# A change to a kernel

A Trainium2 kernel in raw Bass. Each change is traced through the code before it is run; then its result is given, and at the end why.

## The inputs

From the reference program:

~~~python
D_MODEL = 1024
BATCH = 1
SEQ = 256
DEPTH = 2
HEAD_DIM = 64
DIL_PAIRS = ((128, 1), (512, 4), (2048, 16))
N_DIL_GROUPS = len(DIL_PAIRS)
DIL_HEADS_PER_GROUP = 4
DIL_HEADS = N_DIL_GROUPS * DIL_HEADS_PER_GROUP
SB_HEADS = 4
DIL_WIDTH = DIL_HEADS * HEAD_DIM
SB_WIDTH = SB_HEADS * HEAD_DIM
DIL_OUT_WIDTH = DIL_HEADS_PER_GROUP * HEAD_DIM
N_BRANCHES = 2
IN_COLS = 3 * DIL_WIDTH + 3 * SB_WIDTH + N_BRANCHES * D_MODEL
D_FF = 2816
CONV_WIDTH = 3
ROPE_THETA = 500000.0
ROPE_DIM = HEAD_DIM // 4
Q_BLOCK = 128
NORM_EPS = 1e-5
MAX_POS_OFFSET = 4096
MASK_VALUE = -1e30
CHUNK = 64
N_MEM = 256
EPS = 1e-6
NEG_INF = -1e30
H_A = 8
DH_A = 64
D_LAT = 128
H_IDX = 8
DH_IDX = 64
TOPK_MAX = 256
H_B = 4
DH_B = 64
H_C = 16
H_C_KV = 2
G_C = H_C // H_C_KV
DH_C = 64
WINDOW = 128
WIN_CHUNKS = WINDOW // CHUNK
BAND = (WIN_CHUNKS + 1) * CHUNK
H_X = 4
DH_X = 64
D_FF_2 = 4 * D_MODEL
N_BUCKETS = 32
MAX_DIST = 1024
H_BIAS = H_A + H_B + H_C
N_EVEN = (DEPTH + 1) // 2
N_ODD = DEPTH // 2
def setup_inputs(seed=0):
    out = dict(first_inputs(seed))
    for name, value in second_inputs(seed + 1).items():
        if name != "x":
            out[name + "_2"] = value
    return out
def setup_inputs(seed=0):
    import zlib
    import numpy as np
    out = dict(_drawn_inputs(seed))
    spreads = {}
    factors = {'od_sinks_2': 8.0}
    for name, (base, spread) in spreads.items():
        noise = np.random.default_rng([zlib.crc32(name.encode()), seed]).standard_normal(out[name].shape)
        drawn = base * np.exp(spread * noise) if base else spread * noise
        out[name] = __import__('jax').numpy.asarray(drawn.astype(out[name].dtype))
    for name, factor in factors.items():
        out[name] = (out[name] * factor).astype(out[name].dtype)
    return out
~~~

## The kernel

This version passes the check below. Parts that the changes do not touch are left out, as marked.

~~~python
from contextlib import ExitStack
import concourse.bass as bass
import numpy as np
from concourse import mybir
F32 = mybir.dt.float32
F32R = mybir.dt.float32r
BF16 = mybir.dt.bfloat16
I32 = mybir.dt.int32
ALU = mybir.AluOpType
ACT = mybir.ActivationFunctionType
AX = mybir.AxisListType
P = 128
TT = 2
SEQ = TT * P
D = 1024
KD = D // P
DEPTH = 2
HD = 64
# ... lines 19 to 60 left out
SCALE = HD ** -0.5
EPS1, EPS2 = 1e-5, 1e-6
# ... lines 63 to 74 left out
BAND_SKEW = 16
BAND_LOADS = P // BAND_SKEW
BAND_W = 512
PITCH = 512
# ... lines 79 to 112 left out
        self.groups = {}
        self.by_number = []
# ... lines 115 to 127 left out
        self.groups[key] = len(self.by_number)
        self.by_number.append((mode, self.n_act, self.n_dve))
def build_network(nc, a, out):
    plan = Plan()
# ... lines 132 to 200 left out
        for tt in range(TT):
            plan.group(("ox", l, tt), "split")
        plan.job(("wo", l), tall(a["xa_wo_2"][l], 0, 2))
        for tt in range(TT):
# ... lines 205 to 223 left out
    NORM = {k: i for i, k in enumerate(norms)}
    GAIN_ROWS = 19
    FINAL_ROW = GAIN_ROWS - 1
    GAINS_AT = 8 * (FF1 // P)
    gain_row = {}
# ... lines 229 to 233 left out
    with ExitStack() as ctx:
        def sb(name, shape, dt=F32):
            return ctx.enter_context(nc.sbuf_tensor(name, shape, dt))
        def sem(name):
            return ctx.enter_context(nc.semaphore(name))
# ... lines 239 to 244 left out
        ahi, alo = act2[:, :, 0, :], act2[:, :, 1, :]
        mhi = sb("mhi", [P, KD, SEQ], F32R)
        mlo = sb("mlo", [P, KD, SEQ], F32R)
# ... lines 248 to 254 left out
        gains = sb("gains", [P, KD, GAIN_ROWS])
        conv = sb("conv", [P, FF1 // P, 8])
        ss = sb("ss", [P, len(norms), 4])
# ... lines 258 to 266 left out
        ps = ctx.enter_context(nc.psum_tensor("ps", [P, 8, 512], F32))
        band_dram = nc.dram_tensor("band", [NBIAS, BAND_SKEW * (PITCH + 1) + PITCH], F32, kind="Internal").ap()
# ... lines 269 to 286 left out
        junk_act = work[:, 0:2048].rearrange("p (i n) -> p i n", i=4)
# ... lines 288 to 327 left out
        hi_done = sem("hi_done")
        lo_done = sem("lo_done")
        lo_pool = sem("lo_pool")
# ... lines 331 to 336 stand in the diff
        x_ready = sem("x_ready")
        ss_ready = sem("ss_ready")
        rstd_ready = sem("rstd_ready")
        power_set = sem("power_set")
        mean_ready = sem("mean_ready")
# ... lines 342 to 533 left out
        for key in [k for l in range(DEPTH) for k in (("mix", l), ("ffn", l))] + [("final", 0)] + \
# ... lines 535 to 537 left out
        def x_count(what, l=0):
            return x_after[what, l]
        by_columns = [k for l in range(DEPTH) for k in (("pa", l), ("down", l, NFB - 1))]
        by_columns += [("w2", l, NMB - 1) for l in range(DEPTH)]
        def wait_product(eng, key, tt, c=1):
# ... lines 543 to 581 left out
        rs_count, total = {}, 0
# ... lines 583 to 629 left out
        def bank_of(key):
            if key[0] == "qk2" and key[2] in (2, 3):
                return 2
            if key[0] == "qkx" and key[2] == 2:
                return 5
            if key[0] == "ox":
                return key[2]
            if key[0] == "y1" and key[2] == "b":
                return 6
            if key[0] == "o2" and key[1] % 2 and key[2] < 2:
                return (2, 0)[key[2]]
            if key[0] == "o2" and key[1] % 2 == 0 and key[2] >= 2:
                return (6, 2)[key[2] - 2]
            if key[0] == "xm":
                return ((4, 5, 2, 3), (2, 3, 0, 1))[key[2]][key[3]]
            if key[0] == "xx":
                return (4, 5, 0, 1)[key[2]]
            return 4 + plan.groups[key] % 2
# ... lines 648 to 650 left out
            at = (1024, 2560)[g % 2]
            return work[:, at:at + 512]
        def index_banks(key):
            _, _, qt, g = key
            t = qt * (HA // 2) + g
            return bank_of(key), (6, 7, 6, 7, 6, 7, 7, 7)[t]
        def group_ready(eng, key):
            eng.wait_ge(pe_grp, plan.groups[key] + 1)
        @block.sync
        def _(sp):
            sp.dma_start(ident, a["cst"][:, C_ID:C_ID + P]).then_inc(ident_in, 16)
            x_src = a["x"][0].rearrange("(t p) d -> p t d", p=P)
# ... lines 663 to 668 left out
            sp.dma_start(x[:, :, 512:D], x_src[:, :, 512:D]).then_inc(x_rest_in, 16)
            second = plan.chunks[1][2][0][2]
            sp.dma_start(raw[:, 1, 0:h].rearrange("p (k n) -> p k n", k=kh), second[:, 0:kh, :]).then_inc(second_half_in, 16)
            sp.dma_start(raw[:, 1, h:CH].rearrange("p (k n) -> p k n", k=kh), second[:, kh:2 * kh, :]).then_inc(landed[1], 16)
            for n in range(2, NCH):
# ... lines 674 to 690 left out
                for c0, w, src in srcs:
                    sp.dma_start(dst[:, :, c0:c0 + w], src).then_inc(landed[n % RAW], 16)
            out_dst = out[0].rearrange("(t p) d -> p t d", p=P)
            n_ym = x_count("ym", DEPTH - 1)
            sp.wait_ge(x_ready, n_ym - 2)
            sp.dma_start(out_dst[:, 0, :], x[:, 0, :]).then_inc(stored, 16)
            for c in range(2):
                sp.wait_ge(x_ready, n_ym - 1 + c)
# ... lines 699 to 701 left out
        def _(pool):
# ... lines 703 to 705 left out
            def root(key, n_sums, mean=False, src=None, dst=None):
                i = NORM[key]
                n_ss[0] += n_sums
                if mean:
                    n_mean[0] += 1
                    pool.wait_ge(mean_ready, n_mean[0])
                else:
                    pool.wait_ge(ss_ready, n_ss[0])
                src = ss[:, i, 0:TT] if src is None else src
                dst = rstd[:, i, 0:TT] if dst is None else dst
                nc.gpsimd.tensor_tensor(dst, src, small[:, 0, 0:src.shape[-1]], ALU.pow).then_inc(rstd_ready, 1)
            def split_low(m):
                n, h = divmod(m, 2)
                kc, cols, _ = plan.chunks[n]
# ... lines 720 to 729 left out
            def band_load(h0, n, i):
                at = BAND_SKEW * i
                src = bass.AP(band_dram.tensor, h0 * line + P - 1 - at, [[PITCH, BAND_SKEW], [line, n], [1, SEQ]])
# ... lines 733 to 737 left out
            for l in range(DEPTH):
# ... lines 739 to 756 left out
                row = rstd_row.unsqueeze(1).to_broadcast([P, 2, SEQ])
# ... lines 758 to 782 left out
            for l in range(DEPTH):
# ... lines 784 to 800 left out
                else:
                    n_odd = HG * (l // 2)
                    def spread_weights(g):
                        pool.wait_ge(weights_ready, 2 * (l // 2) + g // 2 + 1)
                        if g >= 2:
                            pool.wait_ge(pe_grp, plan.groups["o2", l, g - 2] + 1)
# ... lines 807 to 810 left out
                    for g in range(2):
                        blk = slice(2 * g, 2 * g + 2)
                        pool.wait_ge(heads_hi, n_odd + g + 1)
                        nc.gpsimd.tensor_tensor(mlo[:, blk, :], two(odd_heads_at(g)), mhi[:, blk, :].bitcast(F32), ALU.subtract).then_inc(heads_lo, 1)
                    spread_weights(2)
                    spread_weights(3)
                for k, key in enumerate(("y2", "yx", "ym")):
# ... lines 818 to 823 left out
                    if key == "yx":
                        i = NORM[key, l]
                        for tt in range(TT):
                            root((key, l), 2, True, ss[:, i, tt:tt + 1], rstd[:, i, tt:tt + 1])
                    elif key == "ym" and l == DEPTH - 1:
                        i = NORM[key, l]
                        for tt in range(TT):
                            root((key, l), 2, True, ss[:, i, tt:tt + 1], rstd[:, i, tt:tt + 1])
                        break
                    else:
                        root((key, l), 4, True)
                    pool.wait_ge(x_ready, x_count(key, l))
                    if k < 2:
                        pool.dma_start(gain_b[:], a["norm_g_2"][l, 3 + 2 * k].partition_broadcast(P)).then_inc(gainb_in, 16)
# ... lines 838 to 844 stand in the diff
                kc, cols, _ = plan.chunks[n]
                kh, m = kc // 2, 2 * n + h
                if stream:
                    place = stream["place"]((k0 + (h + 1) * kh - 1) // 2)
                    stream["need"](place)
# ... lines 850 to 922 left out
            def spread_row(key, l):
                pe.wait_ge(rstd_ready, rs_count[key, l])
# ... lines 925 to 928 left out
            def wide_job(key, hi, lo, banks, n=512, stream=None, before={}, ks=(0, KD // 2), middles={}, skip=0):
                ids = plan.jobs[key]
                for j, i in enumerate(ids):
                    for h in range(2):
# ... lines 933 to 936 left out
                        half_chunk(i, h, hi, lo, ks[j], [[(0, n, banks[tt])] for tt in range(TT)], j == 0, j == len(ids) - 1, stream,
                                   middle=middles.get(2 * j + h))
            def column_chunk(n, hi, lo, k0, bank, first, inside=None, last=None):
                for c in range(2):
                    for h in range(2):
                        m = 2 * n + h
                        if c == 0:
                            wait_lo(pe, m)
                        wh, wl = (w[:, m % HL, 512 * c:512 * c + 512] for w in (whi, wlo))
                        for tt in range(TT):
# ... lines 947 to 960 stand in the diff
                for tt in range(TT):
                    for c in range(2):
                        o = ps[:, bank(tt, c), :]
                        for h in range(2):
# ... lines 965 to 968 left out
                            xh, xl = (t[:, k0 + h, tt * P:tt * P + P] for t in (hi, lo))
# ... lines 970 to 991 left out
            def group_bank(key):
                back = 4 if key[0] == "xm" and (key[2] == 0 or key[3] > 1) or key[0] == "xx" and key[2] > 1 else 2
                t = plan.groups[key]
                if t >= back:
                    mode, na, nd = plan.by_number[t - back]
                    if mode == "act":
                        pe.wait_ge(grp_act, na)
                    else:
                        pe.wait_ge(grp_dve, nd)
                return ps[:, bank_of(key), :]
            def turn_blocks(key, srcs):
                bank = group_bank(key)
                for j, src in enumerate(srcs):
                    mm = nc.tensor.transpose(bank[:, j * P:j * P + P], src, ident)
                mm.then_inc(pe_grp, 1)
# ... lines 1007 to 1013 stand in the diff
                        t = turned[0]
                        if t == 0 and spares[0]:
                            spare(spares[0], spares[2])
                        if each:
                            ready(t)
                        elif t % 2 == 0:
                            ready(t // 2)
                        g = gs[t]
                        turn_blocks((tag, l, g), [src[:, tt, (2 * g + b) * P:(2 * g + b + 1) * P] for b in range(2) for tt in range(TT)])
# ... lines 1023 to 1029 stand in the diff
                        waited[0] += 1
                return dict(turn_to=turn_to, need=need, place=gs.index, ahead=ahead)
            def x_half(n):
                return lambda h: pe.wait_ge(x_ready, n - 1 + h)
            def x_quarters(n):
                return lambda g: pe.wait_ge(x_ready, n - 2 + min(g, 2))
            def attention_steps(key):
# ... lines 1037 to 1081 left out
                def column_values(i):
# ... lines 1083 to 1086 left out
                    for b in range(n):
                        for u, d in pair:
                            row = half(d["slot"])
# ... lines 1090 to 1135 left out
            def memory_stream(l):
                return stream("mem", l, o_nat, lambda h: pe.wait_ge(mem_in, 16 * (l + 1)))
# ... lines 1138 to 1165 left out
            sx = stream("x1", 0, x, lambda h: pe.wait_ge((x_in, x_rest_in)[h], 16))
            def first_half():
                def block(hi, w, k, start=False):
                    for tt in range(TT):
# ... lines 1170 to 1182 stand in the diff
                block(ahi, wlo, 0)
                pe.wait_ge(x_mid_in, 16)
                sx["turn_to"](1)
                pe.wait_ge(grp_dve, nd)
                block(alo, whi, 0)
                pe.wait_ge(hi_done, 1)
                block(ahi, whi, 1)
                block(alo, whi, 1)
                wait_lo(pe, 0)
                block(ahi, wlo, 1)
            for l in range(DEPTH):
# ... lines 1194 to 1282 left out
                def between_heads(i):
# ... lines 1284 to 1296 left out
                    if i == 3:
                        pe.wait_ge(grp_dve, plan.by_number[plan.groups["y1", l, "b"]][2])
                    if i == 5:
                        pe.wait_ge(gate_pre, gates_taken(l, 2, 1))
                _, turn_head, _ = attention_steps(("dil", l))
                attention(("dil", l), between_heads)
                pe.wait_ge(attended_lo, l + 1)
                pe.wait_ge(gate_pre, 2 * NGC * (l + 1))
# ... lines 1305 to 1311 stand in the diff
                def up(b, stream=None):
                    g, (na, nb) = NFB * l + b, plan.jobs["up", l, b]
                    if b:
                        pe.wait_ge(a_sum, g)
                    turned_chunk(na, 6, stream)
# ... lines 1317 to 1319 left out
                def down(b):
                    pe.wait_ge(ulo, NFB * l + b + 1)
                    tall_job(("down", l, b), mhi, mlo, 2 * (b % 4), lambda tt, c: yb(tt, c), b == 0, b == NFB - 1,
# ... lines 1323 to 1339 left out
            for l in range(DEPTH):
# ... lines 1341 to 1352 left out
                def taken(*k):
                    pe.wait_ge(grp_act, plan.by_number[plan.groups[(k[0], l) + k[1:]]][1])
# ... lines 1355 to 1414 left out
                last = len(order) - 1
# ... lines 1416 to 1534 left out
                def first_up():
                    def turn_to(tt, g):
                        pe.wait_ge(x_ready, x_count("yx", l) - 3 + 2 * tt + g // 2)
                        turn_blocks(("xm", l, tt, g), [x[:, tt, (2 * g + b) * P:(2 * g + b + 1) * P] for b in range(2)])
# ... lines 1539 to 1541 left out
                    def high(step, tt, g, fs=(0, 1)):
                        m, (wh, _) = weights(step, g)
                        if tt == 0 and g % 2 == 0:
                            pe.wait_ge(hi_done, m + 1)
                        if step == 0:
                            pe.wait_ge(grp_dve, plan.by_number[plan.groups["xm", l, tt, g]][2])
                        rows_ = slice(tt * P, tt * P + P)
                        for f in fs:
                            both = ps[:, step_bank(step) + f, :].rearrange("p (i n) -> p i n", i=2)[:, :, rows_]
                            for k in (2 * g, 2 * g + 1):
                                nc.tensor.matmul(both, wh[:, k % 4, f * P:f * P + P], act2[:, k, :, rows_], start=k == 0 and tt == 0, stop=False)
# ... lines 1553 to 1562 left out
                    for g in range(3):
                        turn_to(0, g)
                    spare(2, 7)
                    high(0, 0, 0)
                    high(1, 0, 0, (0,))
                    turn_to(0, 3)
                    high(0, 0, 1)
                    high(1, 0, 0, (1,))
                    high(1, 0, 1)
                    high(0, 0, 2)
                    turn_to(1, 0)
                    high(1, 0, 2)
                    high(0, 0, 3)
                    turn_to(1, 1)
                    high(1, 0, 3)
                    for g in range(4):
                        high(0, 1, g)
                        if g < 2:
                            turn_to(1, g + 2)
                        low_weights(0, g)
                        high(1, 1, g)
# ... lines 1584 to 1591 left out
                pe.wait_ge(grp_dve, plan.by_number[plan.groups["qkx", l, 0]][2])
                pe.wait_ge(grp_act, plan.by_number[plan.groups["qkx", l, 1]][1])
# ... lines 1594 to 1601 left out
                pe.wait_ge(grp_dve, plan.by_number[plan.groups["qkx", l, 2]][2])
# ... lines 1603 to 1612 left out
                pe.wait_ge(grp_dve, plan.by_number[plan.groups["ox", l, 0]][2])
# ... lines 1614 to 1616 left out
                pe.wait_ge(grp_dve, plan.by_number[plan.groups["ox", l, 1]][2])
# ... lines 1618 to 1634 left out
        def _(act):
            n_split = [0]
            n_link = [0]
            def link(ins):
                n_link[0] += 1
                ins.then_inc(act_chain, 1)
                act.wait_ge(act_chain, n_link[0])
            def split_half(m_last):
                while n_split[0] <= min(m_last, 2 * NCH - 1):
                    m = n_split[0]
                    n, h = divmod(m, 2)
                    kc, cols, _ = plan.chunks[n]
                    w = kc // 2 * cols
                    if m == 0:
                        act.wait_ge(first_half_in, 16)
                        nc.scalar.copy(whi[:, 0, 512:w], raw[:, 0, 512:w]).then_inc(hi_done, 1)
                        n_split[0] += 1
                        continue
                    elif m == 2:
                        act.wait_ge(second_half_in, 16)
                    elif h == 0 or m in (1, 3):
                        act.wait_ge(landed[n % RAW], plan.landed[n])
                    if m >= HL:
                        act.wait_ge(pe_out, 2 * (m - HL + 1))
                    nc.scalar.copy(whi[:, m % HL, 0:w], raw[:, n % RAW, h * w:h * w + w]).then_inc(hi_done, 1)
                    n_split[0] += 1
# ... lines 1661 to 1664 left out
            def scaled(key, norm, dst, n, banks, func=ACT.Copy, signal=ev_act):
                act.wait_ge(rstd_ready, rs_count[norm])
                for tt in range(TT):
                    product(key, tt)
                    nc.scalar.activation(dst(tt), ps[:, banks[tt], 0:n], func, scale=rstd[:, NORM[norm], tt:tt + 1]).then_inc(signal, 1)
            def stream_hi(tag, l, hi, row=None, gs=range(4), col=None):
                for g in gs:
                    key = (tag, l, g)
                    group_ready(act, key)
                    bank = ps[:, bank_of(key), :]
                    if col is not None:
                        nc.scalar.activation(hi[:, 2 * g:2 * g + 2, :], two(bank), ACT.Copy, scale=col).then_inc(grp_act, 1)
# ... lines 1677 to 1683 stand in the diff
                group_ready(act, key)
                bank = ps[:, bank_of(key), 0:cols]
                nc.scalar.activation(dst, bank, func, scale=scale).then_inc(grp_act, 1)
            def blocks(t, b0, n=2):
                return t[:, b0:b0 + n, :].rearrange("p b n -> p (b n)")
            def attention(key, each=None):
# ... lines 1690 to 1692 left out
                def exponents(i):
# ... lines 1694 to 1698 left out
                    nc.scalar.activation(step_of(1536, u, d), step_of(0, u, d), ACT.Exp, scale=-1.0,
                                         bias=low[:, d["qt"], s:s + 1], accum_out=den[:, d["qt"], s:s + 1]).then_inc(at_e, 1)
# ... lines 1701 to 1733 left out
            def memory_product(l, which, bank):
# ... lines 1735 to 1737 left out
                for tt in range(TT):
                    nc.scalar.activation(kvn[:, tt, c0:c0 + 256], ps[:, bank, 256 * tt:256 * tt + 256], ACT.Copy,
                                         scale=rstd[:, NORM["mem", l], tt:tt + 1]).then_inc(ev_act, 1)
# ... lines 1741 to 1847 left out
            def squares(job, key, l, banks=yb, cs=(0, 1), tiles=range(TT)):
                i = NORM[key, l]
                for c in cs:
                    for tt in tiles:
                        product(job(c), tt, c)
                        nc.scalar.activation(junk_act[:, 2 * c + tt, :], ps[:, banks(tt, c), :], ACT.Square, scale=D ** -0.5,
                                             accum_out=ss[:, i, 2 * c + tt:2 * c + tt + 1]).then_inc(ss_ready, 1)
            for l in range(DEPTH):
# ... lines 1856 to 1871 left out
                def even_take(k):
                    key = (k[0], l) + k[1:]
                    if k[0] == "idx":
# ... lines 1875 to 1880 left out
                        for i, at in enumerate(index_banks(key)):
                            ins = nc.scalar.activation(relu_i[:, t % 2, i * SEQ:i * SEQ + nk], ps[:, at, 0:nk], ACT.Relu)
# ... lines 1883 to 1903 left out
                last = 4 * (len(order) - 1)
# ... lines 1905 to 1983 left out
                act.wait_ge(x_ready, x_count("y2", l))
                nc.scalar.activation(junk_act[:, 0:2, :].rearrange("p i n -> p (i n)"), x[:, 1, :], ACT.Square, scale=D ** -0.5,
                                     accum_out=ss[:, NORM["xx", l], 1:2]).then_inc(ss_ready, 1)
                memory_product(l, "k", 2)
                split_half(n0 + 12)
                act.wait_ge(rstd_ready, rs_count["xx", l])
                act.wait_ge(q_out, l + 1)
                nc.scalar.activation(proj[:, 0, 0:256], ps[:, 6, 0:256], ACT.Copy, scale=rstd[:, NORM["xx", l], 0:1]).then_inc(q0_ready, 1)
# ... lines 1992 to 1994 left out
                nc.scalar.activation(qT[:, 0:2, 0:P], ps[:, bank_of(key), 0:SEQ].rearrange("p (b n) -> p b n", b=2), ACT.Copy,
                                     scale=-SCALE).then_inc(grp_act, 1)
                us, u0 = units_of["cross", l], first_unit["cross", l]
                for i, d in enumerate(us):
# ... lines 1999 to 2002 left out
                    nc.scalar.activation(step_of(1536, u, d), scores_of(u, d), ACT.Exp, scale=-1.0,
                                         bias=low[:, d["qt"], s:s + 1], accum_out=den[:, d["qt"], s:s + 1]).then_inc(at_e, 1)
# ... lines 2005 to 2008 left out
                def cross_hi(tt):
                    key = ("ox", l, tt)
                    group_ready(act, key)
                    nc.scalar.copy(mhi[:, 0:2, tt * P:tt * P + P], ps[:, bank_of(key), 0:SEQ].rearrange("p (b n) -> p b n", b=2)).then_inc(grp_act, 1)
                def cross_square(tt, c):
                    wait_cross_out(act, l, tt, c)
                    at = 2 * c + tt
                    nc.scalar.activation(junk_act[:, at, :], ps[:, yxb(tt, c), :], ACT.Square, scale=D ** -0.5,
                                         accum_out=ss[:, NORM["yx", l], at:at + 1]).then_inc(ss_ready, 1)
                def up_hi(tt, g):
                    key, row = ("xm", l, tt, g), gain_row["xm", l]
                    group_ready(act, key)
                    for b in range(2):
                        ins = nc.scalar.activation(ahi[:, 2 * g + b, tt * P:tt * P + P], ps[:, bank_of(key), b * P:b * P + P], ACT.Copy,
                                                   scale=gains[:, 2 * g + b, row:row + 1])
                    ins.then_inc(grp_act, 1)
                cross_hi(0)
                split_half(n0 + 15)
                cross_hi(1)
                cross_square(0, 0)
                cross_square(0, 1)
                cross_square(1, 0)
                split_half(n0 + 16)
                up_hi(0, 0)
                cross_square(1, 1)
                for g in (1, 2, 3):
                    up_hi(0, g)
# ... lines 2036 to 2041 stand in the diff
                    split_half(m + 4)
                    wait_turned(act, m // 2)
                    if g:
                        act.wait_ge(m_sum, g)
                    nc.scalar.copy(two(low_part), halves_of(step_bank(b))[1]).then_inc(m_low, 1)
                    if b == 0:
                        split_half(m + 5)
                        spread_row("xm", l)
# ... lines 2050 to 2062 left out
        def _(dve):
# ... lines 2064 to 2066 left out
            def mark(ins):
                n_link[0] += 1
                ins.then_inc(chain, 1)
                return n_link[0]
            def after(n):
                dve.wait_ge(chain, n)
            def link(ins):
                after(mark(ins))
            def split_half(m_last):
                while n_split[0] <= min(m_last, 2 * NCH - 1):
                    m = n_split[0]
                    if m in low_by_pool:
                        n_split[0] += 1
                        continue
                    n, h = divmod(m, 2)
                    kc, cols, _ = plan.chunks[n]
                    w = kc // 2 * cols
                    dve.wait_ge(hi_done, m + 1)
                    if m == 0:
                        nc.vector.tensor_tensor(wlo[:, 0, 512:w], raw[:, 0, 512:w], whi[:, 0, 512:w].bitcast(F32), ALU.subtract).then_inc(lo_done, 1)
                        n_split[0] += 1
                        continue
                    nc.vector.tensor_tensor(wlo[:, m % HL, 0:w], raw[:, n % RAW, h * w:h * w + w],
                                            whi[:, m % HL, 0:w].bitcast(F32), ALU.subtract).then_inc(lo_done, 1)
                    n_split[0] += 1
# ... lines 2092 to 2095 left out
            def group_bank(key):
                return ps[:, bank_of(key), :]
            def hi_ready(key):
                dve.wait_ge(grp_act, plan.by_number[plan.groups[key]][1])
            def stream_lo(tag, l, hi, lo, row=None, gs=range(4), col=None):
                for g in gs:
                    key = (tag, l, g)
                    hi_ready(key)
                    bank = group_bank(key)
                    at = slice(2 * g, 2 * g + 2)
                    if col is not None:
                        nc.vector.scalar_tensor_tensor(out=lo[:, at, :], in0=two(bank), scalar=col, in1=hi[:, at, :].bitcast(F32),
                                                       op0=ALU.mult, op1=ALU.subtract).then_inc(grp_dve, 1)
                    elif row is None:
                        nc.vector.tensor_tensor(lo[:, at, :], two(bank), hi[:, at, :].bitcast(F32), ALU.subtract).then_inc(grp_dve, 1)
                    else:
                        for b in range(2):
                            ins = nc.vector.scalar_tensor_tensor(out=lo[:, 2 * g + b, :], in0=bank[:, b * SEQ:(b + 1) * SEQ],
                                                                 scalar=gains[:, 2 * g + b, row:row + 1],
                                                                 in1=hi[:, 2 * g + b, :].bitcast(F32), op0=ALU.mult, op1=ALU.subtract)
                        ins.then_inc(grp_dve, 1)
            def blocks(t, b0, n=2):
                return t[:, b0:b0 + n, :].rearrange("p b n -> p (b n)")
            def lo_of(key, hi, lo, b0):
                hi_ready(key)
                nc.vector.tensor_tensor(blocks(lo, b0), group_bank(key), blocks(hi, b0).bitcast(F32), ALU.subtract).then_inc(grp_dve, 1)
            n_sq = [0]
            def eps_of(key):
                return EPS1 if key[0] in ("x1", "xf", "final") else EPS2
            def squares(key, src, width, tiles=range(TT), junk=junk):
                i = NORM[key]
                for tt in tiles:
                    if n_sq[0]:
                        dve.wait_ge(ss_ready, n_sq[0])
                    nc.vector.tensor_tensor_reduce(out=junk[:, 0:width], in0=src(tt), in1=src(tt), scale=1.0 / width, scalar=eps_of(key), op0=ALU.mult,
                                                   op1=ALU.add, accum_out=ss[:, i, tt:tt + 1]).then_inc(ss_ready, 1)
                    n_sq[0] += 1
            def attention(key, before=None, each=None):
# ... lines 2134 to 2145 left out
                def biased(i):
# ... lines 2147 to 2151 left out
                    nc.vector.tensor_tensor_reduce(out=step_of(0, u, d), in0=scores_of(u, d), in1=d["bias"], scale=1.0,
                                                   scalar=nsink[:, s:s + 1] if key[0] == "odd" else 3e38, op0=ALU.add, op1=ALU.min,
                                                   accum_out=low[:, d["qt"], s:s + 1]).then_inc(at_t, 1)
# ... lines 2155 to 2234 left out
            for l in range(DEPTH):
# ... lines 2236 to 2268 left out
                for j in range(QKV1 // 512):
                    split_half(2 * plan.jobs["in1", l, j][-1] + 5)
                    if j == 2:
# ... lines 2272 to 2278 left out
                        x1, x2 = qk[:, :, :, 0:8], qk[:, :, :, 8:16]
# ... lines 2280 to 2334 left out
                def gate_b(c, tt):
                    product(("pb", l), tt)
                    gt = gates[:, tt, D + 512 * c:D + 512 * c + 512]
                    return mark(nc.vector.tensor_tensor(gt, ps[:, yb(tt, c), :], gt, ALU.mult))
# ... lines 2339 to 2342 left out
                def mix(g):
                    o = o_nat[:, :, SEQ * g:SEQ * g + SEQ]
                    nc.vector.tensor_tensor(o, o, gates[:, :, D + SEQ * g:D + SEQ * g + SEQ], ALU.add).then_inc(mixed, 1)
# ... lines 2346 to 2348 left out
                dve.wait_ge(grp_dve, plan.by_number[plan.groups[key]][2])
# ... lines 2350 to 2352 left out
                dve.wait_ge(attended_hi, l + 1)
                nc.vector.tensor_tensor(blocks(mlo, 4), attended, blocks(mhi, 4).bitcast(F32), ALU.subtract).then_inc(attended_lo, 1)
                dve.wait_ge(gate_done, 2 * l + 1)
# ... lines 2356 to 2369 stand in the diff
                after(n)
                mix(2)
                mix(3)
                split_half(f0 + GATE_HALVES + 7)
                stream_lo("mix", l, mhi, mlo, gs=(2, 3))
                def add_out(j):
                    for tt in range(TT):
                        product(("out1", l, j), tt)
                        xs = x[:, tt, 512 * j:512 * j + 512]
                        ins = nc.vector.tensor_tensor(xs, xs, ps[:, yb(tt, j), :], ALU.add)
                    ins.then_inc(x_ready, 1)
                n0 = 2 * plan.jobs["out1", l, 1][0]
                split_half(n0 + 1)
                add_out(0)
                split_half(n0 + 3)
# ... lines 2385 to 2393 stand in the diff
                    dve.wait_ge(a_low, g + 1)
                    if g:
                        dve.wait_ge(a_scaled, g)
# ... lines 2397 to 2400 left out
                def convolve(b):
# ... lines 2402 to 2408 left out
                    for lag in (1, 2):
                        after(n)
                        for f in range(2):
                            w = conv[:, 2 * b + f, 3 * l + 2 - lag:3 * l + 3 - lag]
                            o = cv[:, f * SEQ + lag:(f + 1) * SEQ]
                            ins = nc.vector.scalar_tensor_tensor(out=o, in0=up_as[:, f * SEQ:(f + 1) * SEQ - lag], scalar=w, in1=o,
                                                                 op0=ALU.mult, op1=ALU.add)
                            if lag == 2 and f == 1:
                                ins.then_inc(conv_ready, 1)
# ... lines 2418 to 2426 left out
                def low_up(b):
# ... lines 2428 to 2430 left out
                    nc.vector.tensor_tensor(blocks(mlo, 2 * (b % 4)), ut, blocks(mhi, 2 * (b % 4)).bitcast(F32), ALU.subtract).then_inc(ulo, 1)
                for b in range(NFB):
                    na, nb = plan.jobs["up", l, b]
# ... lines 2434 to 2453 left out
                for c in range(2):
                    for tt in range(TT):
                        product(("down", l, NFB - 1), tt, c)
                        xs = x[:, tt, 512 * c:512 * c + 512]
                        ins = nc.vector.scalar_tensor_tensor(out=xs, in0=ps[:, yb(tt, c), :], scalar=rstd[:, NORM["xf", l], tt:tt + 1],
# ... lines 2459 to 2476 left out
            def add_normed(key, l, jobs, mid=None, banks=yb, before_second=None):
# ... lines 2478 to 2485 left out
                def add(cs):
                    for tt in range(TT):
                        ins = nc.vector.scalar_tensor_tensor(out=x[:, tt, cs], in0=ystep[:, tt, cs], scalar=rstd[:, NORM[key, l], tt:tt + 1],
                                                             in1=x[:, tt, cs], op0=ALU.mult, op1=ALU.add)
                    ins.then_inc(x_ready, 1)
# ... lines 2491 to 2523 left out
                def add(tt, cs):
                    return nc.vector.scalar_tensor_tensor(out=x[:, tt, cs], in0=ystep[:, tt, cs], scalar=rstd[:, i, tt:tt + 1],
                                                          in1=x[:, tt, cs], op0=ALU.mult, op1=ALU.add)
# ... lines 2527 to 2540 left out
            for l in range(DEPTH):
# ... lines 2542 to 2582 left out
                def lambda_sums():
                    for i in range(2):
                        if i:
                            dve.wait_ge(lam_arg, i)
                        nc.vector.tensor_tensor_reduce(out=junk[:, 512:576], in0=lam_rows[:, 128 * i:128 * i + 64], in1=lam_rows[:, 128 * i + 64:128 * i + 128],
                                                       scale=1.0, scalar=0.0, op0=ALU.mult, op1=ALU.add,
                                                       accum_out=small[:, 6, i:i + 1]).then_inc(lam_arg, 1)
# ... lines 2590 to 2615 left out
                def odd_keys():
                    dve.wait_ge(ev_act, evs_act2(l, "in2", 2))
                    kd = kdup.rearrange("p (t k i d) -> p t k i d", t=TT, k=2, i=2)
                    for tt in range(TT):
                        ins = nc.vector.tensor_copy(kd[:, tt], proj[:, tt, 1024:1152].rearrange("p (k d) -> p k d", d=HD).unsqueeze(2)
# ... lines 2621 to 2652 left out
                last = 4 * (len(order) - 1)
# ... lines 2654 to 2757 left out
                dve.wait_ge(ss_ready, n_sq[0])
                t = ss[:, NORM["xx", l], 1:2]
                nc.vector.tensor_scalar(t, t, EPS2, None, ALU.add).then_inc(mean_ready, 1)
# ... lines 2761 to 2774 left out
                def query_out():
                    dve.wait_ge(rstd_ready, rs_count["xx", l])
                    wait_turned(dve, plan.jobs["wq", l][0])
                    nc.vector.tensor_scalar(proj[:, 1, 0:256], ps[:, 7, 0:256], rstd[:, NORM["xx", l], 1:2], None, ALU.mult).then_inc(q1_ready, 1)
# ... lines 2779 to 2792 left out
                def gain(tt, c):
                    wait_cross_out(dve, l, tt, c)
                    dve.wait_ge(ss_ready, first_square + 2 * tt + c + 1)
                    cs = slice(512 * c, 512 * c + 512)
                    return mark(nc.vector.tensor_tensor(ystep[:, tt, cs], ps[:, yxb(tt, c), :], gain_b[:, cs], ALU.mult))
                def mean(tt):
                    dve.wait_ge(ss_ready, first_square + 2 * tt + 2)
                    nc.vector.scalar_tensor_tensor(out=ss[:, norm, tt:tt + 1], in0=ss[:, norm, tt:tt + 1], scalar=EPS2,
                                                   in1=ss[:, norm, TT + tt:TT + tt + 1], op0=ALU.add, op1=ALU.add).then_inc(mean_ready, 1)
                def add(tt, c):
                    cs = slice(512 * c, 512 * c + 512)
                    nc.vector.scalar_tensor_tensor(out=x[:, tt, cs], in0=ystep[:, tt, cs], scalar=rstd[:, norm, tt:tt + 1],
                                                   in1=x[:, tt, cs], op0=ALU.mult, op1=ALU.add).then_inc(x_ready, 1)
                def up_lo(tt, g):
                    key, row = ("xm", l, tt, g), gain_row["xm", l]
                    hi_ready(key)
                    for b in range(2):
                        ins = nc.vector.scalar_tensor_tensor(out=alo[:, 2 * g + b, tt * P:tt * P + P], in0=group_bank(key)[:, b * P:b * P + P],
                                                             scalar=gains[:, 2 * g + b, row:row + 1],
                                                             in1=ahi[:, 2 * g + b, tt * P:tt * P + P].bitcast(F32), op0=ALU.mult, op1=ALU.subtract)
                    ins.then_inc(grp_dve, 1)
                lows(0)
                lows(1)
# ... lines 2816 to 2829 left out
                mean(0)
                n = gain(0, 1)
                dve.wait_ge(rstd_ready, rs_count["yx", l])
                after(n)
                add(0, 0)
                add(0, 1)
                gain(1, 0)
                up_lo(0, 0)
                mean(1)
                n = gain(1, 1)
                for g in (1, 2, 3):
                    up_lo(0, g)
                    if g > 1:
                        if g == 2:
                            dve.wait_ge(rstd_ready, rs_count["yx second", l])
                            after(n)
                        add(1, g - 2)
                for g in range(4):
# ... lines 2848 to 2854 stand in the diff
                    split_half(2 * n + 4)
                    dve.wait_ge(m_low, g + 1)
                    nc.vector.tensor_tensor(two(up_a), halves_of(step_bank(b))[0], two(low_part), ALU.add).then_inc(m_sum, 1)
                    if b == 0:
                        split_half(2 * n + 5)
                    dve.wait_ge(row_ready, row_at("xm", l))
                    dve.wait_ge(m_sum, g + 1)
                    row = rstd_row.unsqueeze(1).to_broadcast([P, 2, SEQ])
                    k = mark(nc.vector.scalar_tensor_tensor(out=two(up_b), in0=two(up_a), scalar=0.0, in1=row, op0=ALU.max, op1=ALU.mult))
                    after(k)
# ... lines 2865 to 2869 left out
                    nc.vector.tensor_tensor(blocks(mlo, 2 * (b % 4)), ut, blocks(mhi, 2 * (b % 4)).bitcast(F32), ALU.subtract).then_inc(m_lo, 1)
# ... lines 2871 to 2900 left out
~~~

## The check

Each version is built for the chip and then run in the instruction-level simulator with its race detector on. The run must end, and the outputs must be finite and agree with the reference within bounds. A version can fail by a data race, a semaphore race, a deadlock, NaN or inf, wrong values, a read of memory that it has not written, or a refusal by the build. The simulator fills memory that was never written with NaN and refuses most reads of bytes that still belong to an earlier tile. The race detector takes semaphore waits and drains, with what follows from them, as order. Queue order serves between TensorE's matmuls and transposes, except in the row-tile case below; on another engine it does not order a compute instruction's write after an earlier compute instruction's read, whatever the distance. It also counts as data races, when nothing orders them, two engines on one PSUM bank and 32-partition quadrant, reads included; two matmuls from different row tiles of one tiling mode into one bank and quadrant; and two Pool instructions in which different Q7 cores both read or both write the same 16 partitions, the cores being counted from each operand's start partition. A wait on an engine's compute instruction covers its earlier compute instructions. Most reads of SBUF or PSUM bytes last written under another tensor's name are refused, padding included.

## Change 1, to the kernel above

~~~diff
--- before.py
+++ after.py
@@ -331,6 +331,7 @@
         pe_out = sem("pe_out")
         pe_grp = sem("pe_grp")
         grp_act = sem("grp_act")
+        first_block_hi = sem("first_block_hi")
         grp_dve = sem("grp_dve")
         ev_act = sem("ev_act")
         ev_dve = sem("ev_dve")
@@ -838,7 +839,7 @@
                         if key == "yx":
                             for h in range(2):
                                 split_low(2 * plan.jobs["w1", l, 1][0] + h)
-                        root((("xx", "xm")[k], l), 2, k == 0)
+                        root((("xx", "xm")[k], l), 2, True)
         @block.tensor
         def _(pe):
             def half_chunk(n, h, hi, lo, k0, outs, first, final, stream=None, at=(0, 0), middle=None):
@@ -947,14 +948,14 @@
                             xh, xl = (t[:, k0 + h, tt * P:tt * P + P] for t in (hi, lo))
                             o = ps[:, bank(tt, c), :]
                             nc.tensor.matmul(o, xh, wh, start=first and h == 0, stop=False)
+                            if last and c == h == 1 and tt == 0:
+                                last()
                             nc.tensor.matmul(o, xh, wl, start=False, stop=False)
                             mm = nc.tensor.matmul(o, xl, wh, start=False, stop=h == 1)
                             if c == 1:
                                 mm.then_inc(pe_out, 1)
                             elif h == 1:
                                 mm.then_inc(cols_out, 1)
-                            if last and c == h == 1 and tt == 0:
-                                last()
                         if inside and c == 1 and h == 0:
                             inside()
             def tile_chunk(n, hi, lo, k0, bank):
@@ -1007,7 +1008,7 @@
             def spare(n, bank):
                 for _ in range(n):
                     nc.tensor.matmul(ps[:, bank, :], ident_b[:], ident_b[:].unsqueeze(1).to_broadcast([P, 4, P]), start=True, stop=True)
-            def stream(tag, l, src, ready, gs=(0, 1, 2, 3), spares=(0, 0, 0), ahead=2, each=False):
+            def stream(tag, l, src, ready, gs=(0, 1, 2, 3), spares=(0, 0, 0), ahead=2, each=False, rest=False):
                 turned, waited = [0], [0]
                 def turn_to(i):
                     while turned[0] <= min(i, 3):
@@ -1023,7 +1024,7 @@
                         turned[0] += 1
                 def need(i):
                     while waited[0] <= i:
-                        turn_to(waited[0] + ahead - 1)
+                        turn_to(3 if rest and waited[0] == 1 else waited[0] + ahead - 1)
                         if waited[0] == 0 and spares[1]:
                             spare(spares[1], spares[2])
                         pe.wait_ge(grp_dve, plan.by_number[plan.groups[tag, l, gs[waited[0]]]][2])
@@ -1170,13 +1171,12 @@
                         mm = nc.tensor.matmul(ps[:, yb(tt, 0), :], hi[:, k, tt * P:tt * P + P], w[:, 0, 512 * k:512 * k + 512], start=start, stop=False)
                         if w is wlo and k == 1:
                             mm.then_inc(pe_out, 1)
-                key = ("x1", 0, 0)
-                _, na, nd = plan.by_number[plan.groups[key]]
+                _, _, nd = plan.by_number[plan.groups["x1", 0, 0]]
                 pe.wait_ge(ident_b_ready, 1)
                 spare(2, 0)
                 sx["turn_to"](0)
                 spare(2, 0)
-                pe.wait_ge(grp_act, na)
+                pe.wait_ge(first_block_hi, 1)
                 pe.wait_ge(first_hi, 1)
                 block(ahi, whi, 0, True)
                 pe.wait_ge(first_lo, 1)
@@ -1305,7 +1305,7 @@
                 sm = stream("mix", l, o_nat, lambda g: pe.wait_ge(mixed, 4 * l + g + 1), ahead=1, each=True)
                 tall_job(("pa", l), mhi, mlo, 4, lambda tt, c: 4 + 2 * c + tt, True, True, last=lambda: sm["turn_to"](0))
                 sm["turn_to"](1)
-                sf = stream("xf", l, x, x_half(x_count("mix", l)))
+                sf = stream("xf", l, x, x_half(x_count("mix", l)), rest=True)
                 wide_job(("out1", l, 0), mhi, mlo, [yb(0, 0), yb(1, 0)], stream=sm,
                          middles={1: lambda: sm["turn_to"](2)}, before={2: lambda: sm["turn_to"](3)})
                 wide_job(("out1", l, 1), mhi, mlo, [yb(0, 1), yb(1, 1)], before={2: lambda: sf["turn_to"](1)})
@@ -1677,7 +1677,9 @@
                     elif row is None:
                         nc.scalar.copy(hi[:, 2 * g:2 * g + 2, :], two(bank)).then_inc(grp_act, 1)
                     else:
-                        nc.scalar.activation(hi[:, 2 * g, :], bank[:, 0:SEQ], ACT.Copy, scale=gains[:, 2 * g, row:row + 1])
+                        ins = nc.scalar.activation(hi[:, 2 * g, :], bank[:, 0:SEQ], ACT.Copy, scale=gains[:, 2 * g, row:row + 1])
+                        if key == ("x1", 0, 0):
+                            ins.then_inc(first_block_hi, 1)
                         nc.scalar.activation(hi[:, 2 * g + 1, :], bank[:, SEQ:512], ACT.Copy,
                                              scale=gains[:, 2 * g + 1, row:row + 1]).then_inc(grp_act, 1)
             def take(key, dst, scale=1.0, cols=512, func=ACT.Copy):
@@ -2036,6 +2038,9 @@
                 split_half(n0 + 17)
                 for g in range(4):
                     up_hi(1, g)
+                act.wait_ge(x_ready, x_count("yx", l))
+                nc.scalar.activation(junk_act[:, 0:2, :].rearrange("p i n -> p (i n)"), x[:, 1, :], ACT.Square, scale=D ** -0.5,
+                                     accum_out=ss[:, NORM["xm", l], 1:2]).then_inc(ss_ready, 1)
                 split_half(n0 + 18)
                 for b in range(NMB):
                     g, m = NMB * l + b, 2 * plan.jobs["w1", l, b][0]
@@ -2356,14 +2361,14 @@
                 gate_b(0, 0)
                 gate_b(0, 1)
                 gate_b(1, 0)
+                gate_b(1, 1)
                 dve.wait_ge(gate_done, 2 * l + 2)
                 gate_a(0, 0)
                 after(gate_a(0, 1))
                 mix(0)
                 mix(1)
+                stream_lo("mix", l, mhi, mlo, gs=(0,))
                 gate_a(1, 0)
-                gate_b(1, 1)
-                stream_lo("mix", l, mhi, mlo, gs=(0,))
                 n = gate_a(1, 1)
                 stream_lo("mix", l, mhi, mlo, gs=(1,))
                 split_half(f0 + GATE_HALVES + 5)
@@ -2385,9 +2390,10 @@
                 stream_lo("xf", l, ahi, alo, row=gain_row["xf", l], gs=(0, 1))
                 split_half(n0 + 5)
                 add_out(1)
+                split_half(n0 + 6)
+                stream_lo("xf", l, ahi, alo, row=gain_row["xf", l], gs=(2, 3))
                 split_half(n0 + 7)
                 dve.wait_ge(x_ready, x_count("mix", l))
-                stream_lo("xf", l, ahi, alo, row=gain_row["xf", l], gs=(2, 3))
                 squares(("xf", l), lambda tt: x[:, tt, :], D)
                 def sum_a(b):
                     g = NFB * l + b
@@ -2848,7 +2854,11 @@
                     up_lo(1, g)
                 split_half(n0 + 17)
                 dve.wait_ge(x_ready, x_count("yx", l))
-                squares(("xm", l), lambda tt: x[:, tt, :], D)
+                squares(("xm", l), lambda tt: x[:, tt, :], D, (0,))
+                n_sq[0] += 1
+                dve.wait_ge(ss_ready, n_sq[0])
+                t = ss[:, NORM["xm", l], 1:2]
+                nc.vector.tensor_scalar(t, t, EPS2, None, ALU.add).then_inc(mean_ready, 1)
                 split_half(n0 + 18)
                 for b in range(NMB):
                     g, n = NMB * l + b, plan.jobs["w1", l, b][0]
~~~

### Trace

1. The hunks in order.
 - New semaphore `first_block_hi`.
 - Pool `root` for `xx`/`xm`: now always `mean=True`.
 - PE `column_chunk`: `last()` moves ahead of two matmuls.
 - PE `stream`: new argument `rest`, changing `need`; `sf` uses it.
 - PE `first_half`: waits `first_block_hi` instead of `grp_act`.
 - ACT `stream_hi`: increments `first_block_hi` for `("x1", 0, 0)`.
 - ACT: Square of `x[:, 1, :]` into `junk_act[:, 0:2]` and `ss[:, NORM["xm"], 1:2]`.
 - DVE: `gate_b(1, 1)` and `stream_lo("mix", gs=(0,))` move earlier.
 - DVE: `stream_lo("xf", gs=(2, 3))` moves ahead of half `n0+7`.
 - DVE: `squares(("xm", l))` takes tile 0 only, then adds EPS2 to tile 1.

2. `first_block_hi`. Can PE read `ahi` too early? `block(ahi, whi, 0, True)` and `block(ahi, wlo, 0)` read only `hi[:, 0, ...]`, tt=0,1. The first activation writes `hi[:, 0, :]`, all 256 columns, and carries the increment. Block 1 of `ahi` is read after `pe.wait_ge(grp_dve, nd)`; DVE's low for that group waits `grp_act`, incremented by the second activation, which covers both. The key occurs once, so the count is 1 and the wait 1. Whether the x1 call passes a row is on an omitted line; the gain rows fit the edited branch. PE writes the `yb` banks meanwhile and group 1 goes to bank 5, while ACT still reads bank 4. Closed on the printed lines.

3. `last()` in `column_chunk`. At c=1, h=1, tt=0 open groups are in bank 4+2*1+0=6 and, from tt=1 at h=0, in bank 4+2*1+1=7. `sm["turn_to"](0)` waits `mixed >= 4*l+1` and transposes into `4 + groups % 2`, bank 4 or 5. The Trainium skill's PSUM page says clearing written bits is limited to the bank written, so banks 6 and 7 keep their sums. Are banks 4 and 5 free? They hold pa, c=0. DVE reads both in `gate_a(0, 0)` and `gate_a(0, 1)`, then `after(gate_a(0, 1))`, then `mix(0)` increments `mixed`. Both reads precede the transposes. Does `mixed` depend on the two matmuls now behind `last()`? `gate_a(0, *)` needs c=0, signalled by `cols_out` at h=1 of c=0, already issued. `gate_b(1, 1)` needs pb, issued before pa. No cycle.

4. `gate_b(1, 1)` early. It multiplies `gates[:, 1, D+512:D+1024]` with `ps[:, yb(1, 1), :]`. It now runs after only `gate_done >= 2*l+1`. The lines that increment `gate_done` are left out. The three calls already under that wait cover c=0 for both tiles and c=1 for tile 0, which fits one increment for a whole branch; no printed line shows otherwise. The result is read by `mix(2)` and `mix(3)` after `after(n)`, with n from `gate_a(1, 1)`, a later mark that covers it.

5. `stream_lo("mix", gs=(0,))` ahead of `gate_a(1, 0)`. It writes `mlo` blocks 0 and 1 while pa may still read blocks 4 and 5, so they are disjoint. pb's reads were issued before the transposes, whose `pe_grp` ACT waited for before `grp_act`. `gate_a(1, 0)` reads bank 6 later than before. Could PE overwrite bank 6 once `grp_dve` is raised? out1 writes the `yb` banks and mix/xf turns go to 4 and 5. Bank 6 is written by `up`, whose first stream block waits on xf groups that DVE signals after `gate_a(1, 1)`. `turn_to(2)` waits `mixed >= 4*l+3`, also after it. No conflict and no cycle: hi and lo of mix group 0 need nothing from gate_a c=1.

6. `rest=True`. need(0): turn_to(1). need(1): turn_to(3), turning groups 2 and 3 before waiting for group 1's low. Group 2's bank waits for group 0 to be read and group 3's bank for group 1. DVE issues those lows before `add_out(1)`. Readiness: t=2 waits `x_ready` for the second half; t=3 follows it on the same queue. `add_out(1)` needs out1 j=1, issued before `up(0)`. The new turn needs only group 1's low, which need(1) waits for anyway.

7. `stream_lo("xf", gs=(2, 3))` before low half `n0+7`. DVE now waits for hi half `n0+6` and the hi groups, a weaker condition than before. Could PE want low `n0+7` before transposing group 3? The transpose is issued at need(1), ahead of the matmuls for places 2 and 3, so the lows of groups 2 and 3 cannot depend on `n0+7`. `squares(("xf", l))` keeps its `x_ready` wait in front.

8. ss and mean counts for xm. Let N be `n_sq` at that point. `mean(1)` waited `first_square + 4`, so all N increments landed before the second `yx` root, before `add(1, *)`, and so before `x_ready` reaches `x_count("yx", l)`. ACT waits that value before its Square, hence its increment is above N and cannot satisfy the wait for N falsely. Tile 0 gives one, ACT one, and `n_sq` becomes N+2; DVE waits N+2, so both are required in either order. DVE adds EPS2 and raises `mean_ready` once; Pool's `n_mean` also grows by one per layer. `n_ss` still adds 2. The ordering `yx`, `yx second`, `xm` matches DVE's `mean(0)`, `mean(1)`, `tensor_scalar`.

9. Values. Square with scale `D ** -0.5` and accumulation gives the sum of x²/D; EPS2 is added afterwards. Tile 0 starts from EPS2 inside the reduce. Both are the same mean plus epsilon. The operands are SBUF and legal on each engine.

10. Memory of the new Square. It writes `work[:, 0:1024]`. The latest earlier ACT writes there are `cross_square(0, 0)` and `(1, 0)`; `x_ready` implies their `ss_ready`, so they are complete. Does DVE's concurrent tile 0 square share bytes? `junk` is defined on omitted lines; the `xx` norm, too, has ACT write this same range for tile 1, but its DVE part is omitted. Does `low_part` overlap? Its place is also omitted; DVE's `up_a` write waits `m_low`, which covers the Square. Not decidable from printed lines, and none shows an overlap.

11. Deadlock through ACT's new wait. `up_hi(1, 2)` already needs PE's turn, which waits `x_ready` at count-3+2+1 = the full count. The wait adds nothing. DVE's N+2 wait comes after all `up_lo(1, g)`, and ACT needs nothing later from DVE before the Square.

12. Weighing: no printed line gives a fault. The riskiest access is ACT's Square into `junk_act[:, 0:2]`; `act.wait_ge(x_ready, x_count("yx", l))` orders it after earlier users, while its separation from `junk` and `low_part` remains unseen. The early `gate_b(1, 1)` is next. The forecast is that the version will pass.

Verdict before the run: it passes the check (chance of passing: 80 in 100).

### Result

The version passed the check. It also gave the right result on a Trainium2 chip.

## Why change 1 passed

A near version failed with a data race:

~~~text
PsumBankConflict: PSUM bank conflict (core 0): DVE READ(ps) and the earlier Activation READ(ps) both use PSUM bank 5, partitions 0-31, and nothing orders them: the earlier instruction is Activation instruction #6 and engine DVE is only synchronized with Activation instructions through #5.
Prior Instruction I-9702 : ACT Activation out=[dt.float32r@act2_set+512:[[4096, 128], [1, 256]]] in=[dt.float32@ps_set+2816:[[4096, 128], [1, 256]], 0, dt.float32@gains_set+19:[[152, 128], [1, 1]], 0] func=ActivationFunctionType.Copy  update:S[grp_act]++1
[cut]
~~~

From that version to this one (the hunks that bear on the fault; 12 others are left out):

~~~diff
--- before.py
+++ after.py
@@ -332,5 +332,5 @@
         pe_grp = sem("pe_grp")
         grp_act = sem("grp_act")
-        block_hi = sem("block_hi")
+        first_block_hi = sem("first_block_hi")
         grp_dve = sem("grp_dve")
         ev_act = sem("ev_act")
@@ -656,7 +656,4 @@
             t = qt * (HA // 2) + g
             return bank_of(key), (6, 7, 6, 7, 6, 7, 7, 7)[t]
-        blocks_hi = {}
-        def block_high(key):
-            blocks_hi[key] = len(blocks_hi) + 1
         def group_ready(eng, key):
             eng.wait_ge(pe_grp, plan.groups[key] + 1)
@@ -1175,11 +1172,10 @@
                         if w is wlo and k == 1:
                             mm.then_inc(pe_out, 1)
-                key = ("x1", 0, 0)
-                _, _, nd = plan.by_number[plan.groups[key]]
+                _, _, nd = plan.by_number[plan.groups["x1", 0, 0]]
                 pe.wait_ge(ident_b_ready, 1)
                 spare(2, 0)
                 sx["turn_to"](0)
                 spare(2, 0)
-                pe.wait_ge(block_hi, 1)
+                pe.wait_ge(first_block_hi, 1)
                 pe.wait_ge(first_hi, 1)
                 block(ahi, whi, 0, True)
@@ -1682,7 +1678,7 @@
                         nc.scalar.copy(hi[:, 2 * g:2 * g + 2, :], two(bank)).then_inc(grp_act, 1)
                     else:
-                        block_high(key)
-                        nc.scalar.activation(hi[:, 2 * g, :], bank[:, 0:SEQ], ACT.Copy,
-                                             scale=gains[:, 2 * g, row:row + 1]).then_inc(block_hi, 1)
+                        ins = nc.scalar.activation(hi[:, 2 * g, :], bank[:, 0:SEQ], ACT.Copy, scale=gains[:, 2 * g, row:row + 1])
+                        if key == ("x1", 0, 0):
+                            ins.then_inc(first_block_hi, 1)
                         nc.scalar.activation(hi[:, 2 * g + 1, :], bank[:, SEQ:512], ACT.Copy,
                                              scale=gains[:, 2 * g + 1, row:row + 1]).then_inc(grp_act, 1)
@@ -2025,8 +2021,8 @@
                     key, row = ("xm", l, tt, g), gain_row["xm", l]
                     group_ready(act, key)
-                    block_high(key)
                     for b in range(2):
-                        nc.scalar.activation(ahi[:, 2 * g + b, tt * P:tt * P + P], ps[:, bank_of(key), b * P:b * P + P], ACT.Copy,
-                                             scale=gains[:, 2 * g + b, row:row + 1]).then_inc((block_hi, grp_act)[b], 1)
+                        ins = nc.scalar.activation(ahi[:, 2 * g + b, tt * P:tt * P + P], ps[:, bank_of(key), b * P:b * P + P], ACT.Copy,
+                                                   scale=gains[:, 2 * g + b, row:row + 1])
+                    ins.then_inc(grp_act, 1)
                 cross_hi(0)
                 split_half(n0 + 15)
@@ -2107,6 +2106,5 @@
                 for g in gs:
                     key = (tag, l, g)
-                    if row is None:
-                        hi_ready(key)
+                    hi_ready(key)
                     bank = group_bank(key)
                     at = slice(2 * g, 2 * g + 2)
@@ -2118,8 +2116,4 @@
                     else:
                         for b in range(2):
-                            if b:
-                                hi_ready(key)
-                            else:
-                                dve.wait_ge(block_hi, blocks_hi[key])
                             ins = nc.vector.scalar_tensor_tensor(out=lo[:, 2 * g + b, :], in0=bank[:, b * SEQ:(b + 1) * SEQ],
                                                                  scalar=gains[:, 2 * g + b, row:row + 1],
@@ -2817,9 +2812,6 @@
                 def up_lo(tt, g):
                     key, row = ("xm", l, tt, g), gain_row["xm", l]
+                    hi_ready(key)
                     for b in range(2):
-                        if b:
-                            hi_ready(key)
-                        else:
-                            dve.wait_ge(block_hi, blocks_hi[key])
                         ins = nc.vector.scalar_tensor_tensor(out=alo[:, 2 * g + b, tt * P:tt * P + P], in0=group_bank(key)[:, b * P:b * P + P],
                                                              scalar=gains[:, 2 * g + b, row:row + 1],
~~~

The riskiest place is the early signal on block 0 of group `("x1", 0, 0)`. `first_block_hi` fires while ACT still has to read the second half of the same bank for block 1. Only PE waits on it, and `block(ahi, whi, 0, True)` reads just block 0 of `ahi` in SBUF. DVE reads the bank in `stream_lo`, after `hi_ready(key)`. That waits on `grp_act`, incremented by the block 1 activation, so both ACT reads are over.

The near version let DVE start block 0 after `dve.wait_ge(block_hi, blocks_hi[key])` and called `hi_ready(key)` only at `b == 1`. The message shows the result. ACT instruction #6 reads `ps` from 2816 = 5*512 + 256, the second half of bank 5. It writes `act2` at 512 (block 1, high) with gain offset 19 (block 1, row 0). DVE was synchronized only through #5, likely the block 0 activation. The DVE instruction is not printed; likely it is the low of block 0.

The deciding rule is in the check, the message and the Trainium skill's PSUM page: two engines on one bank and quadrant conflict, reads against reads included, even at disjoint columns. Splitting a bank by columns therefore does not separate them. The near `up_lo` had the same early wait; its own failure is not run.

The trace in hindsight. The forecast was right. Step 2 held the deciding line, "DVE's low for that group waits `grp_act`", but used it for PE's read of `ahi` and never raised the two engines' reads of one bank.

Step 2 is false in "group 1 goes to bank 5, while ACT still reads bank 4". The message puts ACT's read for block 1 of a group 0, likely that of `x1`, in bank 5, and the printed hunks of the near diff change no plan line. Group 1, if numbered next, goes to bank 4.

Steps 4, 5 and 10 rested partly on left-out lines: the `gate_done` increments, where `up` writes, and the places of `junk` and `low_part`. The simulator pass settles for the checker that these give no race there. The correct chip run shows right values only for that run.

To carry over. When a semaphore is raised between two ACT reads of one PSUM bank and quadrant, list its waiters: one that reads only the SBUF result can go on, but another engine that touches that bank and quadrant must wait for the last read, even at other columns, unless ACT's later read itself waits for that engine.
